# A change to a kernel

A Trainium2 kernel in Tile. Each change is traced through the code before it is run; then its result is given, and at the end why.

## The inputs

From the reference program:

~~~python
D_MODEL = 2048
BATCH = 1
SEQ = 512
DEPTH = 1
D_MIX = D_MODEL
D_FOURIER = D_MIX // 2
N_FOURIER_GROUPS = 4
FOURIER_GROUP = D_FOURIER // N_FOURIER_GROUPS
D_MLSTM = D_MIX - D_FOURIER
N_MLSTM_HEADS = 4
HEAD_V = D_MLSTM // N_MLSTM_HEADS
HEAD_QK = HEAD_V // 2
D_QK = N_MLSTM_HEADS * HEAD_QK
N_GATES = 4 * N_MLSTM_HEADS
D_IN = D_FOURIER + 2 * D_QK + 2 * D_MLSTM + N_GATES
CHUNK = 64
D_FF = 5632
CONV_W = 3
N_MOD = 6
EPS = 1e-6
M_INIT = -1e30
kernel_name = "hybrid_fnet_mlstm_convffn_adaln_block"
_drawn_inputs = setup_inputs
def setup_inputs(seed: int = 0) -> dict:
    key = jax.random.key(seed)
    ks = jax.random.split(key, 20)
    f32 = jnp.float32
    H = N_MLSTM_HEADS
    x = jax.random.normal(ks[0], (BATCH, SEQ, D_MODEL), f32)
    c = jax.random.normal(ks[1], (BATCH, D_MODEL), f32)
    w_ada = jax.random.normal(ks[2], (D_MODEL, N_MOD * D_MODEL), f32) * (0.5 * D_MODEL ** -0.5)
    b_ada = 0.02 * jax.random.normal(ks[3], (N_MOD * D_MODEL,), f32)
    norm1_w = 1.0 + 0.02 * jax.random.normal(ks[4], (D_MODEL,), f32)
    w_in = jax.random.normal(ks[5], (D_MODEL, D_IN), f32) * (D_MODEL ** -0.5)
    bi_f = -1.0 + 0.1 * jax.random.normal(ks[6], (H,), f32)
    bf_f = jnp.linspace(3.0, 6.0, H, dtype=f32) + 0.1 * jax.random.normal(ks[7], (H,), f32)
    bi_b = -1.0 + 0.1 * jax.random.normal(ks[8], (H,), f32)
    bf_b = jnp.linspace(3.0, 6.0, H, dtype=f32) + 0.1 * jax.random.normal(ks[9], (H,), f32)
    b_gates = jnp.concatenate([bi_f, bf_f, bi_b, bf_b])
    mlstm_norm_w = 1.0 + 0.02 * jax.random.normal(ks[10], (D_MLSTM,), f32)
    w_out = jax.random.normal(ks[11], (D_MIX, D_MODEL), f32) * (D_MIX ** -0.5)
    norm2_w = 1.0 + 0.02 * jax.random.normal(ks[12], (D_MODEL,), f32)
    w_up = jax.random.normal(ks[13], (D_MODEL, 2 * D_FF), f32) * (D_MODEL ** -0.5)
    w_conv = jax.random.normal(ks[14], (CONV_W, 2 * D_FF), f32) * (CONV_W ** -0.5)
    b_conv = 0.02 * jax.random.normal(ks[15], (2 * D_FF,), f32)
    w_down = jax.random.normal(ks[16], (D_FF, D_MODEL), f32) * (D_FF ** -0.5)
    norm_f_w = 1.0 + 0.02 * jax.random.normal(ks[17], (D_MODEL,), f32)
    return {"x": x, "c": c, "w_ada": w_ada, "b_ada": b_ada, "norm1_w": norm1_w,
            "w_in": w_in, "b_gates": b_gates, "mlstm_norm_w": mlstm_norm_w, "w_out": w_out,
            "norm2_w": norm2_w, "w_up": w_up, "w_conv": w_conv, "b_conv": b_conv,
            "w_down": w_down, "norm_f_w": norm_f_w}
def setup_inputs(seed=0):
    import zlib
    import numpy as np
    out = dict(_drawn_inputs(seed))
    spreads = {}
    factors = {'norm1_w': 8.0, 'mlstm_norm_w': 27.951, 'norm2_w': 8.0, 'b_conv': 8.0, 'norm_f_w': 8.182}
    for name, (base, spread) in spreads.items():
        noise = np.random.default_rng([zlib.crc32(name.encode()), seed]).standard_normal(out[name].shape)
        drawn = base * np.exp(spread * noise) if base else spread * noise
        out[name] = __import__('jax').numpy.asarray(drawn.astype(out[name].dtype))
    for name, factor in factors.items():
        out[name] = (out[name] * factor).astype(out[name].dtype)
    return out
~~~

## The kernel

This version passes the check below. Parts that the changes do not touch are left out, as marked.

~~~python
from contextlib import ExitStack
from functools import partial
import numpy as np
import concourse.bass as bass
import concourse.tile as tile
from concourse import mybir
from concourse._compat import with_exitstack
F32 = mybir.dt.float32
F32R = mybir.dt.float32r
I32 = mybir.dt.int32
AF = mybir.ActivationFunctionType
ALU = mybir.AluOpType
PSUM = bass.MemoryType.PSUM
P = 128
D = 2048
S = 512
KT = D // P
NH = 4
DK = 128
DV = 256
DFF = 5632
NF = DFF // P
EPS = 1e-6
NEG = -1e30
QSCALE = DK ** -0.5
KBLOCKS = [4, 4, 4, 4, 3]
NPLAIN = 6
# ... lines 28 to 33 stand in the diff
_o = 0
for _n, _w in (("bada", 96), ("n1", 16), ("n2", 16), ("nf", 16), ("bg", 1), ("mn", 8), ("c", 16)):
    VC[_n] = _o
    _o += _w
NVEC = _o
@with_exitstack
def block_kernel(ctx: ExitStack, tc: tile.TileContext, xT, vec, wada, wg, wqk, wv0, wvu,
                 wout, wup, wdown, cst, rmask, ftab, crow, cvec, outT):
    nc = tc.nc
    mm = nc.tensor.matmul
    const = ctx.enter_context(tc.tile_pool(name="const", bufs=1))
# ... lines 45 to 50 stand in the diff
    pX = px.enter_context(tc.tile_pool(name="pX", bufs=1, side="right"))
    mov = big.tile([P, 8 * 2048], F32R, name="mov")
    mov512 = mov.rearrange("p (i c) -> p i c", c=S)
    movt = mov.rearrange("p (t u h k c) -> p t u h k c", t=2, u=2, h=2, k=8)
    def T512(name, dt=F32):
        return tmp["p"].tile([P, S], dt, tag="t", name=name)
    vt = const.tile([P, NVEC], F32, name="vt")
    identr = const.tile([P, P], F32R, name="identr")
    ident = identr.bitcast(F32)
    def load_consts():
        nc.sync.dma_start(vt, vec)
        nc.scalar.activation(vcols("c", 0, KT), vcols("c", 0, KT), AF.Silu)
        ident0 = T512("ident0")
        nc.sync.dma_start(ident0[:, 0:P], cst[:, 0:P])
        nc.vector.tensor_copy(identr, ident0[:, 0:P])
    onesf = const.tile([P, P], F32, name="onesf")
    nc.vector.memset(onesf, 1.0)
# ... lines 68 to 72 left out
    S2 = const.tile([P, KT], F32, name="S2")
    A2 = const.tile([P, KT], F32, name="A2")
    G2 = const.tile([P, KT], F32, name="G2")
# ... lines 76 to 79 left out
    def raw_tile(src, w, name):
        r = wp.tile([P, 1024], F32, tag="raw", bufs=4, name=name)
        nc.sync.dma_start(r[:, :w], src)
        return r
    def split(src, w, name, into=None):
        if into is None:
            hi = wp.tile([P, 1024], F32R, tag="whi", name=name + "h")
            lo = wp.tile([P, 1024], F32R, tag="wlo", name=name + "l")
        else:
            hi, lo = into[:, 0:1024], into[:, 1024:2048]
        nc.scalar.activation(hi[:, :w], src, AF.Copy)
        nc.vector.tensor_tensor(lo[:, :w], src, hi[:, :w].bitcast(F32), op=ALU.subtract)
        return hi, lo
    def rsqrt_cols(dst, src, n, scale):
        v = tiny.tile([P, 8], F32, tag="rs_v", name="rs_v")
        y = tiny.tile([P, 8], F32, tag="rs_y", name="rs_y")
        z = tiny.tile([P, 8], F32, tag="rs_z", name="rs_z")
        v, y, z = v[:, :n], y[:, :n], z[:, :n]
        nc.vector.tensor_scalar(v, src, scale, EPS, op0=ALU.mult, op1=ALU.add)
        nc.vector.tensor_scalar(y.bitcast(I32), v.bitcast(I32), -0.5, float(0x5F3759DF), op0=ALU.mult, op1=ALU.add)
        for it in range(3):
            nc.vector.scalar_tensor_tensor(z, y, -0.5, y, op0=ALU.mult, op1=ALU.mult)
            nc.vector.tensor_tensor(z, z, v, op=ALU.mult)
            nc.vector.scalar_tensor_tensor(dst if it == 2 else y, z, 1.5, y, op0=ALU.add, op1=ALU.mult)
    def bcast_rows(ps, cols, put):
        dg = T512("dg")
        for j in range(cols.shape[1]):
            sl = slice(j * P, (j + 1) * P)
            nc.vector.tensor_scalar(dg[:, sl], ident, cols[:, j:j + 1], None, op0=ALU.mult)
            put(ps[:, sl], onesf, dg[:, sl], start=True, stop=True)
    ada = {"late": []}
    adaD = const.tile([P, 2, KT, 4], F32, name="adaD")
    def load_c(j):
        cr = T512("cr")
        nc.sync.dma_start(cr[0:1, :], crow[:, j * S:(j + 1) * S])
        return cr
    def silu_quarter(dst, ps, cr):
# ... lines 117 to 123 stand in the diff
            nc.vector.scalar_tensor_tensor(r, r, 1.0, sb, op0=ALU.mult, op1=ALU.mult, accum_out=part)
        else:
# ... lines 126 to 132 stand in the diff
            nc.scalar.activation(r, r, AF.Copy, accum_out=part)
    def ada_cols(dst, kind, mod, slot, k0, n, parts):
        ada_late(0)
        s = slice(k0, k0 + n)
        nc.vector.tensor_tensor(dst, adaD[:, slot, s, 0], adaD[:, slot, s, 1], op=ALU.add)
        for i in range(2, parts):
            nc.vector.tensor_tensor(dst, dst, adaD[:, slot, s, i], op=ALU.add)
        nc.vector.scalar_tensor_tensor(dst, dst, 0.0 if kind == "g" else 1.0, vcols("bada", mod * 16 + k0, n),
                                       op0=ALU.add, op1=ALU.add)
        if kind != "g":
            nc.vector.tensor_tensor(dst, dst, vcols(kind, k0, n), op=ALU.mult)
    bt = [None] * 16
    btl = [None] * 16
    def big_tiles(k):
        return mov512[:, k, :], mov512[:, KT + k, :]
    psm = ctx.enter_context(tc.tile_pool(name="psm", bufs=4, space=PSUM))
    pss = ctx.enter_context(tc.tile_pool(name="pss", bufs=4, space=PSUM))
    def side(name):
        return pss.tile([P, S], F32, tag="s", name=name)
    pa = ctx.enter_context(ExitStack())
    pst = pa.enter_context(ExitStack())
    pS = pst.enter_context(tc.tile_pool(name="pS", bufs=1))
    silb = pS.tile([P, D], F32, tag="silb", name="silb")
    ada.update(p=pS, n=8)
    o_t = [None] * 8
    def evac_o(ps, i):
        o_t[i] = pX.tile([P, S], F32, tag=f"x{8 + i}", name=f"o{i}")
        nc.scalar.activation(o_t[i], ps, AF.Copy)
    def evac_qk(ps, which, qk):
        hi, lo = qk[:, 2 * which, :], qk[:, 2 * which + 1, :]
        if which == 0:
            nc.scalar.activation(hi, ps, AF.Copy, scale=QSCALE)
            nc.vector.scalar_tensor_tensor(lo, ps, QSCALE, hi.bitcast(F32), op0=ALU.mult, op1=ALU.subtract)
        else:
            nc.scalar.activation(hi, ps, AF.Copy)
            nc.vector.tensor_tensor(lo, ps, hi.bitcast(F32), op=ALU.subtract)
    def evac_v(ps, t, v):
        nc.scalar.activation(v[:, 0, t, 0:DV], ps, AF.Copy)
        nc.vector.tensor_tensor(v[:, 1, t, 0:DV], ps, v[:, 0, t, 0:DV].bitcast(F32), op=ALU.subtract)
    def ones_cols(v):
        nc.vector.memset(v[:, 0, :, DV:258].bitcast(F32), 1.0)
        nc.vector.memset(v[:, 1, :, DV:258].bitcast(F32), 0.0)
    def kouter(pss_, wh, wl, k):
        for m, ps in enumerate(pss_):
            sl = slice(m * P, (m + 1) * P)
            mm(ps, wh[:, sl], bt[k], start=k == 0, stop=False)
            mm(ps, wh[:, sl], btl[k], start=False, stop=False)
            mm(ps, wl[:, sl], bt[k], start=False, stop=k == KT - 1)
# ... lines 181 to 187 stand in the diff
            for slot, (kind, m, dst) in enumerate(mods):
                for k in range(KT):
                    ada_unit(m, slot, k, u, S, sb, pool=shared)
                    if u == 3 and k == KT - 1:
                        ada_cols(dst, kind, m, slot, 0, KT, 4)
                    yield
    def pace(n):
        for _ in range(n):
            next(ada["g"], None)
    sideq = []
    def tick():
        while sideq:
            if next(sideq[0], None) is not None:
                return
            sideq.pop(0)
    def mtile(ps, src, korder, rh, rl, name, nk=KT):
        for _ in mtile_units(ps, src, korder, rh, rl, name, nk):
            pass
    def mtile_units(ps, src, korder, rh, rl, name, nk=KT, step=None):
        step = step or -(-nk // -(-nk // 8))
        for u0 in range(0, nk, step):
            n = min(step, nk - u0)
            r = raw_tile(src(u0, n), n * P, f"{name}_{u0}")
            wh, wl = split(r[:, :n * P], n * P, f"{name}_{u0}")
            for i in range(n):
                k = korder[u0 + i]
                sl = slice(i * P, (i + 1) * P)
                st, sp = u0 + i == 0, u0 + i == nk - 1
                mm(ps, wh[:, sl], rh[k], start=st, stop=False)
                mm(ps, wh[:, sl], rl[k], start=False, stop=False)
# ... lines 218 to 220 left out
            yield
    KORD = list(range(KT))
    def proj(i, name):
        ps = psm.tile([P, S], F32, tag="mm", name=name)
        mtile(ps, lambda u0, n: wqk[i, u0 // 8], KORD, bt, btl, name)
        pace(8)
# ... lines 227 to 230 left out
    def natural_unit(i, u, name):
        r = raw_tile(wvu[i, u], 1024, f"{name}_{u}")
        return split(r, 1024, f"{name}_{u}")
    def natural(i, name):
        bank = [psm.tile([P, S], F32, tag="mm", name=f"{name}{t}") for t in range(2)]
        acc = [bank[t // 2][:, t % 2 * DV:(t % 2 + 1) * DV] for t in range(4)]
        for u in range(4):
            wh, wl = natural_unit(i, u, name)
            if u == 0:
                for b in bank:
                    mm(b, zeros[:, 0:1].to_broadcast([P, P]), wh[:, 0:S], start=True, stop=False)
            for step, (t, k) in enumerate(token_order(4 * u, 4 * u + 4)):
                sw = slice((k - 4 * u) * DV, (k - 4 * u + 1) * DV)
                sl = slice(t * P, (t + 1) * P)
                mm(acc[t], bt[k][:, sl], wh[:, sw], start=False, stop=False)
                mm(acc[t], btl[k][:, sl], wh[:, sw], start=False, stop=False)
# ... lines 247 to 249 left out
            pace(4)
        return acc
    V0U = [0, 3, 6, 9, 12, 14, KT]
    def v0_unit(u):
        n = (V0U[u + 1] - V0U[u]) * 272
        r = raw_tile(wv0[:, V0U[u] * 272:V0U[u] * 272 + n], n, f"v0_{u}")
        return split(r[:, :n], n, f"v0_{u}")
    def natural_gates(first):
        acc = [psm.tile([P, S], F32, tag="mm", name=f"v0_{t}")[:, 0:272] for t in range(4)]
        for u in range(6):
            wh, wl = first[u] if u < len(first) else v0_unit(u)
            for t, k in token_order(V0U[u], V0U[u + 1]):
                sw = slice((k - V0U[u]) * 272, (k - V0U[u] + 1) * 272)
                sl = slice(t * P, (t + 1) * P)
                mm(acc[t], bt[k][:, sl], wh[:, sw], start=k == 0, stop=False)
                mm(acc[t], btl[k][:, sl], wh[:, sw], start=False, stop=False)
                mm(acc[t], bt[k][:, sl], wl[:, sw], start=False, stop=k == KT - 1)
            pace(3)
# ... lines 268 to 271 left out
    def load_x(k):
        x = (pS if 8 <= k < 13 else pX).tile([P, S], F32, tag=f"x{k}", name=f"x{k}")
        pinned(nc.sync.dma_start, x, xT[k])
        x_t.append(x)
    ssq1 = pS.tile([P, S], F32, tag="ssq", name="ssq1")
    def scale_tile(k):
# ... lines 278 to 294 left out
        else:
            sq = T512("sq")
# ... lines 297 to 306 left out
    g_ps = [side(f"g{i}") if i % 2 else psm.tile([P, S], F32, tag="mm", name=f"g{i}") for i in range(8)]
# ... lines 308 to 327 left out
    g_ps = [psm.tile([P, S], F32, tag="mm", name=f"h{i}") for i in range(4)] + [side("h4"), side("h5")]
# ... lines 329 to 337 left out
        raw = 0 < k < 13
# ... lines 339 to 360 left out
    bias = const.tile([P, 14], F32, name="bias")
# ... lines 362 to 387 left out
    pA = pa.enter_context(tc.tile_pool(name="pA", bufs=1))
    def G64(name):
        return pA.tile([P, 640], F32, tag="pb", bufs=8, name=name)[0:64, 0:S]
# ... lines 391 to 395 left out
        ada.update(p=pA, n=6)
        def unit(c, w, k, acc, first, pool):
            r = pA.tile([P, S], F32, tag="ar", bufs=ada["n"], name=f"wb{k}_{c}")[:, 0:w]
# ... lines 399 to 443 left out
    c2 = pA.tile([P, S], F32R, tag="c2", name="c2")
# ... lines 445 to 448 left out
        for dst, o in ((fr, 0), (ir, 64)):
# ... lines 450 to 452 left out
        nc.scalar.activation(e, e, AF.Exp, scale=-1.0)
# ... lines 454 to 478 left out
    def mlstm(h, qk, v, o):
        ph, pl = [], []
        for t in range(4):
# ... lines 482 to 486 left out
            hi = pA.tile([P, 640], F32R, tag="pb", bufs=8, name=f"ph{h}_{t}")
            lo = pA.tile([P, 640], F32R, tag="pb", bufs=8, name=f"pl{h}_{t}")
            ph.append(hi)
            pl.append(lo)
            for d in range(2):
                j0, j1 = (t * P, S) if d == 0 else (0, (t + 1) * P)
                w = j1 - j0
                dst = slice(0, w) if d == 0 else slice(640 - w, 640)
# ... lines 495 to 506 left out
        for j in range(4):
# ... lines 508 to 520 left out
            dn = tiny.tile([P, 2], F32, tag="dn", name="dn")
# ... lines 522 to 530 left out
            jk = tiny.tile([P, DV], F32, tag="jk", bufs=1, name="jk")
# ... lines 532 to 554 left out
    def gate_rows(acc):
# ... lines 556 to 563 left out
        rows = side("grows")
        mm(rows, grep, graw, start=True, stop=True)
# ... lines 566 to 576 left out
    for h in range(NH):
        qk_t = pA.tile([P, 4, S], F32R, tag="qk", name=f"qk{h}")
        v_t = pA.tile([P, 2, 4, 258], F32R, tag="v", name=f"v{h}")
        if h == 0:
            acc = natural_gates(v0_first)
            rows = gate_rows(acc)
# ... lines 583 to 603 left out
    def fourier_tables():
        th = pA.tile([P, 2048], F32R, tag="qk", name="th")
        tl = pA.tile([P, 2064], F32R, tag="v", name="tl")
        for o, w in ((0, 1024), (1024, 772)):
            r = raw_tile(ftab[:, o:o + w], w, f"ft{o}")
            nc.scalar.activation(th[:, o:o + w], r[:, :w], AF.Copy)
            nc.vector.tensor_tensor(tl[:, o:o + w], r[:, :w], th[:, o:o + w].bitcast(F32), op=ALU.subtract)
        ft.update(th=th, tl=tl)
        yield 1
    sideq.append(fourier_tables())
    def fourier(g, ufs):
        ub = []
        for t in range(2):
            uf = ufs[t]
            hi = pA.tile([P, 640], F32R, tag="pb", bufs=8, name="uh")
            lo = pA.tile([P, 640], F32R, tag="pb", bufs=8, name="ul")
            nc.scalar.activation(hi[:, :S], uf, AF.Copy)
            nc.vector.tensor_tensor(lo[:, :S], uf, hi[:, :S].bitcast(F32), op=ALU.subtract)
            ub.append((hi, lo))
        yield 1
        th, tl = ft["th"], ft["tl"]
        cs = []
        for dt in range(2):
            chi = pA.tile([P, 640], F32R, tag="pb", bufs=8, name="chi")
            clo = pA.tile([P, 640], F32R, tag="pb", bufs=8, name="clo")
            cv = [c[:, 0:516].rearrange("p (a k) -> p a k", a=2) for c in (chi, clo)]
            for c in cv:
                nc.vector.memset(c[:, :, 257:258].bitcast(F32), 0.0)
            for par, n in ((0, 129), (1, 128)):
                ps = side(f"F{g}_{dt}_{par}")
                sl = slice(par * DV + dt * P, par * DV + dt * P + P)
# ... lines 635 to 641 left out
                nc.scalar.activation(cv[0][:, :, par:257:2], pv, AF.Copy)
                nc.vector.tensor_tensor(cv[1][:, :, par:257:2], pv, cv[0][:, :, par:257:2].bitcast(F32), op=ALU.subtract)
            cs.append((chi, clo))
            yield 1
        out = []
        for n, (to, co) in enumerate(((256, 258), (0, 0), (128, 0))):
            ps = side(f"Y{g}_{n}")
# ... lines 649 to 654 left out
            out.append(ps)
        qs = T512("qs")
        nc.scalar.activation(qs[:, :258], out[0][:, :258], AF.Copy)
        for i, (f, b) in enumerate(((ALU.subtract, ALU.add), (ALU.add, ALU.subtract))):
# ... lines 659 to 662 left out
        yield 1
    for g in range(4):
        sideq.append(fourier(g, uf[g] or fold(g, natural(3 + g, f"un{g}"))))
    xa = [None] * 16
# ... lines 667 to 669 left out
    def mix_split(k):
        mh[k], ml[k] = (movt[:, :, k // 8, i, k % 8, :] for i in range(2))
        x = halves(mix[k])
        nc.scalar.activation(mh[k], x, AF.Copy)
        nc.vector.tensor_tensor(ml[k], x, mh[k].bitcast(F32), op=ALU.subtract)
    def load_xa(k):
        xa[k] = XA[k // 8][:, k % 8, :]
        nc.sync.dma_start(xa[k], xT[k])
    keep = ctx.enter_context(tc.tile_pool(name="keep", bufs=1, space=bass.MemoryType.DRAM))
    xkept = keep.tile([KT, P, S], F32, name="xkept")
    def wo_src(m):
        return lambda u0, n: wout[m, u0 // 8]
    def wo_tile(m):
        ps = psm.tile([P, S], F32, tag="mm", name=f"wo{m}")
        return ps, mtile_units(halves(ps), wo_src(m), KORD, mh, ml, f"wo{m}")
    while len(sideq) > 1:
        tick()
    for k in range(14):
        mix_split(k)
    first = [wo_tile(m) for m in range(4)]
    for _, g in first:
        next(g)
    while sideq:
        tick()
    mix_split(14)
    mix_split(15)
    px.close()
    px = ctx.enter_context(ExitStack())
    pX = px.enter_context(tc.tile_pool(name="pXA", bufs=1, side="right", reuse_waits="tile"))
    XA = [pX.tile([P, 8, S], F32, name=f"XA{u}") for u in range(2)]
    for k in range(3):
# ... lines 701 to 715 stand in the diff
            ps, g = wo_tile(m)
            for _ in g:
                pass
        if m + 3 < KT:
            load_xa(m + 3)
        pace(6)
        nc.vector.scalar_tensor_tensor(xa[m], ps, G1[:, m:m + 1], xa[m], op0=ALU.mult, op1=ALU.add)
# ... lines 723 to 743 stand in the diff
            wh, wl = ws[m][k // 8]
            sl = slice(k % 8 * P, (k % 8 + 1) * P)
# ... lines 746 to 834 stand in the diff
        wh, wl = w
        hi, lo = words[i]
        for k in range(nk):
            if k in steps:
                next(norm, None)
            sl = slice(off + k * P, off + (k + 1) * P)
            r = slice(at + k * 256, at + (k + 1) * 256)
            (partial(pinned, mm) if steps else mm)(ps, wh[:, sl], hi[:, r], start=start and k == 0, stop=False,
                                                   skip_group_check=not start)
            mm(ps, wh[:, sl], lo[:, r], start=False, stop=False, skip_group_check=not start)
            mm(ps, wl[:, sl], hi[:, r], start=False, stop=k == nk - 1, skip_group_check=not start)
    gkept = [keep.tile([2, 7, P, n * 256], F32, name=f"gkept{b}") for b, n in enumerate(KBLOCKS)]
    gplain = keep.tile([NPLAIN, 2, P, S], F32, name="gplain")
    kpairs = [(b, i) for b, n in enumerate(KBLOCKS) for i in range(n)]
    pr = ctx.enter_context(ExitStack())
# ... lines 850 to 858 stand in the diff
                nc.vector.tensor_tensor(dst, b, c[i0], op=ALU.add)
            else:
# ... lines 861 to 941 stand in the diff
    def part(b):
        return 1024 * (b % 2)
    def load_words(b):
        n = KBLOCKS[b] * 256
        for i in SEVEN:
            for h in range(2):
                nc.sync.dma_start(words[i][h][:, part(b):part(b) + n].bitcast(F32), gkept[b][h, i - 1])
    plain = [[slot(2 * i + h)[:, 1024:1024 + S] for i in range(NPLAIN)] for h in range(2)]
    def load_plain():
        for i in range(NPLAIN):
            for h in range(2):
                nc.sync.dma_start(plain[h][i].bitcast(F32), gplain[i, h])
    st = pR.tile([P, 8, 256], F32, tag="gst", name="spare")
    spare = [{i: st[:, 3 * j + n, :] for n, i in enumerate((1, 5, 6))} for j in range(2)]
    load_words(0)
    load_words(1)
    off = 0
    for b, nk in enumerate(KBLOCKS):
        w = 2 * nk * P
        for d in range(4):
            ws = weights([wdown[:, off + j * w:off + (j + 1) * w] for j in range(4)], w, f"dn{b}_{d}")
            off += 4 * w
            ps, c, rows = [{}, {}], [{}, {}], [None, None]
            for i, wt in zip(SEVEN, ws):
# ... lines 966 to 972 stand in the diff
                    product(a, i, wt, j * nk * P, nk, part(b), i in (1, 2, 5))
                    quarters(f"dn{b}_{m}", i, a, c[j], rows[j], nG2[:, m:m + 1], G2[:, m + 1:m + 2], spare[j])
            for j in range(2):
                for r in range(2):
                    nc.gpsimd.dma_start(xkept[4 * d + 2 * j + r], rows[j][r], accum_op=ALU.add)
        if b + 2 < len(KBLOCKS):
            load_words(b + 2)
        elif b + 2 == len(KBLOCKS):
            load_plain()
    pr.close()
    pz = ctx.enter_context(tc.tile_pool(name="pz", bufs=1, side="right", reuse_waits="tile"))
    xz = pz.tile([P, KT, S], F32, name="xz")
# ... lines 985 to 991 stand in the diff
        nc.scalar.activation(sq, x, AF.Square)
        if 0 < m < KT - 1:
            nc.gpsimd.tensor_tensor(ssq[:, t], ssq[:, t], sq, op=ALU.add)
        if m % 3 == 2:
            nc.scalar.activation(x, x, AF.Copy, scale=vcol("nf", m))
        return sqt
    def down(m, t=slice(0, S)):
        ps = psm.tile([P, S], F32, tag="mm", name=f"dz_{m}_{t.start}")[:, t]
        base = off + m * NPLAIN * P
        mtile(ps, lambda u0, n: wdown[:, base + u0 * P:base + (u0 + n) * P], list(range(NPLAIN)),
              [g[:, t] for g in plain[0]], [g[:, t] for g in plain[1]], f"dz_{m}_{t.start}", nk=NPLAIN)
        return ps
    for m in range(NWHOLE):
        ps = down(m)
        nc.vector.scalar_tensor_tensor(xa[m], ps, G2[:, m:m + 1], xa[m], op0=ALU.mult, op1=ALU.add)
        add_ssq(m, slice(0, S))
    for it, t in enumerate(TAIL):
        n = t.stop - t.start
        for m in range(NWHOLE, KT):
            ps = down(m, t)
            x = xa[m][:, t]
            nc.vector.scalar_tensor_tensor(x, ps, G2[:, m:m + 1], x, op0=ALU.mult, op1=ALU.add)
            sqt = add_ssq(m, t)
        rps = row_rstd(rstd_cols([ssq, sqt], t))
        rb = T512("rb")[:, t]
        nc.scalar.activation(rb, rps, AF.Copy)
        per = S // n
        for m in range(KT):
            if m % per == 0:
                y = T512("y")
            yt = y[:, m % per * n:(m % per + 1) * n]
            if m % 3 == 2:
                nc.gpsimd.tensor_tensor(yt, xa[m][:, t], rb, op=ALU.mult)
            else:
                nc.vector.scalar_tensor_tensor(yt, xa[m][:, t], vcol("nf", m), rps, op0=ALU.mult, op1=ALU.mult)
            if m % per == per - 1:
                eng = nc.sync if m // per % 2 == 0 or it == 0 else nc.scalar
                eng.dma_start(outT[m + 1 - per:m + 1, :, t].rearrange("m p t -> p m t"),
                              y.rearrange("p (m t) -> p m t", m=per) if per > 1 else y[:, None, 0:n])
def _tables():
    n = np.arange(256, dtype=np.float64)
    ke, ko = np.arange(0, 257, 2), np.arange(1, 256, 2)
    def ang(a, b, mod):
        r = np.outer(a, b) % mod
        return 2 * np.pi * r / mod
# ... lines 1037 to 1063 left out
def _pack(inp):
    f = lambda n: np.asarray(inp[n])
    C = np.ascontiguousarray
# ... lines 1067 to 1073 left out
    cvec = C(np.stack([cols(wc[0]), cols(wc[1]), cols(wc[2]), cols(f("b_conv"))], 1))
# ... lines 1075 to 1078 left out
    qk = lambda h: [t(q0 + h * P), t(k0 + h * P)]
    wg = C(wi[:, np.concatenate([t(o0, 1024)] + qk(0) + qk(1) + qk(2))]).reshape(KT, P, 1792)
    wqk = C(wi[:, np.concatenate(qk(3))].reshape(2, 8, P, 2, P).transpose(3, 0, 2, 1, 4)).reshape(2, 2, P, 1024)
# ... lines 1082 to 1087 left out
    rows = np.concatenate([t(1024, 1024)] + fr)
    wout = C(f("w_out")[rows].reshape(2, 8, P, KT, P).transpose(3, 0, 2, 1, 4)).reshape(KT, 2, P, 1024)
    wup = C(f("w_up").reshape(2, 8, P, 2 * NF, P).transpose(3, 0, 2, 1, 4)).reshape(2 * NF, 2, P, 1024)
# ... lines 1091 to 1102 left out
def kernel(**inputs):
# ... lines 1104 to 1109 left out
    outT = nc.dram_tensor("outT", (KT, P, S), F32, kind="ExternalOutput").ap()
# ... lines 1111 to 1113 left out
    got = np.asarray(r.results[0]["outT"])
    return np.ascontiguousarray(got.reshape(D, S).T)[None]
~~~

## The check

Each version is built for the chip and then run in the instruction-level simulator with its race detector on. The run must end, and the outputs must be finite and agree with the reference within bounds. A version can fail by a data race, a semaphore race, a deadlock, NaN or inf, wrong values, a read of memory that it has not written, or a refusal by the build. The simulator fills memory that was never written with NaN and refuses most reads of bytes that still belong to an earlier tile. Tile gives a tile its slot at its first write; tiles of one tag take their slots in the order in which the code first writes them, while other ready work may be reordered; a deadlock over slots is found when the kernel is built.

## Change 1, to the kernel above

~~~diff
--- before.py
+++ after.py
@@ -28,6 +28,7 @@
 FPLAIN = 2 * sum(KBLOCKS)
 SEVEN = (1, 2, 6, 5, 7, 3, 4)
 NWHOLE = 6
+EARLY = 3
 TAIL = [slice(0, 256), slice(256, 512)]
 HALVES = [slice(0, 256), slice(256, 512)]
 VC = {}
@@ -45,6 +46,7 @@
     big = ctx.enter_context(tc.tile_pool(name="big", bufs=1))
     wp = ctx.enter_context(tc.tile_pool(name="wp", bufs=3))
     tiny = ctx.enter_context(tc.tile_pool(name="tiny", bufs=4))
+    sbp = ctx.enter_context(tc.tile_pool(name="sbp", bufs=1))
     tmps = ctx.enter_context(ExitStack())
     tmp = {"p": tmps.enter_context(tc.tile_pool(name="tmp", bufs=6))}
     px = ctx.enter_context(ExitStack())
@@ -117,7 +119,10 @@
         mm(ps, onesf[0:1, :], cr[0:1, :], start=True, stop=True)
         nc.scalar.activation(dst, ps, AF.Silu)
     def ada_unit(mod, slot, k, u, w, sb, pool=None):
-        r = ada["p"].tile([P, w], F32, tag="ar", bufs=ada["n"], name=f"ad{mod}_{k}_{u}")
+        if "ring" in ada:
+            r = ada["ring"][k % 4]
+        else:
+            r = ada["p"].tile([P, w], F32, tag="ar", bufs=ada["n"], name=f"ad{mod}_{k}_{u}")
         nc.sync.dma_start(r, wada[mod, k, :, u * w:(u + 1) * w])
         part = adaD[:, slot, k, u:u + 1]
         if not ((k if w == S else u) % 2 if pool is None else pool):
@@ -126,7 +131,7 @@
             ada["pool"] = nc.gpsimd.tensor_tensor(r, r, sb, op=ALU.mult)
             ada["late"].append((r, part))
             if w == S:
-                ada_late(2)
+                ada_late(1 if "ring" in ada else 2)
     def ada_late(n):
         while len(ada["late"]) > n:
             r, part = ada["late"].pop(0)
@@ -181,7 +186,7 @@
     def ada_gen(mods, pool, n, shared=None):
         ada.update(p=pool, n=n)
         for u in range(4):
-            sb = pool.tile([P, S], F32, tag="sb", name=f"silu{u}")
+            sb = sbp.tile([P, S], F32, tag="sb", name=f"silu{u}")
             cq = side(f"cq{u}")
             bcast_rows(cq, vcols("c", 4 * u, 4), mm)
             nc.vector.tensor_copy(sb, cq)
@@ -701,15 +706,24 @@
         load_xa(k)
     for _, g in first:
         next(g, None)
-    def add_square(ssq, m, pool=False):
+    ada_late(0)
+    pa.close()
+    pC = ctx.enter_context(tc.tile_pool(name="pC", bufs=1, reuse_waits="tile"))
+    mov2 = pC.tile([P, 5 * 2048], F32R, name="mov2")
+    ring = pC.tile([P, 2048], F32, tag="m13", name="ring")
+    ada["ring"] = [ring[:, i * S:(i + 1) * S] for i in range(4)]
+    def slot(i):
+        return mov[:, i * 2048:(i + 1) * 2048] if i < 8 else mov2[:, (i - 8) * 2048:(i - 7) * 2048]
+    def add_square(ssq, m):
         sq = T512("sq")
         nc.scalar.activation(sq, xa[m], AF.Square)
         if ssq is None:
             return sq
         nc.vector.tensor_tensor(ssq, ssq, sq, op=ALU.add)
         return ssq
+    LAST = (13, 14, 15)
     ssq = None
-    for m in range(KT - 2):
+    for m in range(LAST[0]):
         if m < 4:
             ps = first[m][0]
         else:
@@ -723,21 +737,69 @@
         nc.sync.dma_start(xkept[m], xa[m])
         ssq = add_square(ssq, m)
     pace(4 * 64)
-    def held(i, name):
-        return pA.tile([P, 2048 + 16 * i], F32R, tag=("qk", "v")[i], name=name)
+    del ada["ring"]
     ws = {}
-    for m, into in ((14, held), (15, lambda i, name: None)):
-        ws[m] = [split(raw_tile(wout[m, u], 1024, f"wo{m}_{u}"), 1024, f"wo{m}_{u}", into(u, f"wh{m}_{u}"))
-                 for u in range(2)]
+    for m, into in zip(LAST, ((8, 9), (10, 11), (12, None))):
+        ws[m] = [split(raw_tile(wout[m, u], 1024, f"wo{m}_{u}"), 1024, f"wo{m}_{u}",
+                       into[u] and slot(into[u])) for u in range(2)]
+    cvt = pC.tile([P, 4, 2 * NF], F32, tag="cvt", name="cvt")
+    nc.sync.dma_start(cvt, cvec)
+    nc.vector.tensor_scalar(cvt[:, 0:3, 0:NF], cvt[:, 0:3, 0:NF], -1.0, None, op0=ALU.mult)
     sq = T512("sq")
     rb = T512("rb")
+    words = {1: (0, 1), 2: (2, 3), 3: (6, 7), 4: (4, 5), 5: (8, 9), 6: (10, 11)}
+    words = {i: tuple(slot(j) for j in w) for i, w in words.items()}
     def norm_half(t):
         rc = rstd_cols([ssq, sq], t, partial(pinned, mm))
         yield
         nc.vector.tensor_copy(rb[:, t], row_rstd(rc, partial(pinned, mm)))
         yield
+    def xblock(u, it):
+        return XA[u][:, :, HALVES[it]]
+    def blk(a):
+        return a.rearrange("p (k c) -> p k c", c=256)
+    GROUPS = [slice(0, 4), slice(4, 8)]
+    def words_of(i, b, sign, g):
+        hi, lo = (blk(w)[:, g] for w in words[i])
+        nc.scalar.activation(hi, b[:, g], AF.Copy, scale=sign)
+        nc.vector.scalar_tensor_tensor(lo, b[:, g], sign, hi.bitcast(F32), op0=ALU.mult, op1=ALU.subtract)
+    def norm2_group(u, it, g):
+        b = xblock(u, it)
+        nc.vector.tensor_tensor(b[:, g], b[:, g], rb[:, None, HALVES[it]].to_broadcast([P, 4, 256]), op=ALU.mult)
+        for k in range(8 * u + g.start, 8 * u + g.stop):
+            x = xa[k][:, HALVES[it]]
+            nc.scalar.activation(x, x, AF.Identity, scale=A2[:, k:k + 1], bias=S2[:, k:k + 1])
+    (b11, b12), (b21, b22) = ([xblock(u, it) for it in range(2)] for u in range(2))
+    def minus(dst, a, b, g):
+        nc.vector.tensor_tensor(dst[:, g], a[:, g], b[:, g], op=ALU.subtract)
+    def first_half():
+        for u, b in enumerate((b11, b21)):
+            for g in GROUPS:
+                norm2_group(u, 0, g)
+                words_of(1 + u, b, -1.0, g)
+    def second_half():
+        for g in GROUPS:
+            norm2_group(0, 1, g)
+            minus(b11, b12, b11, g)
+            words_of(5, b11, 1.0, g)
+        yield
+        for g in GROUPS:
+            norm2_group(1, 1, g)
+            minus(b12, b22, b12, g)
+            words_of(3, b22, -1.0, g)
+            minus(b22, b22, b11, g)
+            words_of(6, b22, 1.0, g)
+        yield
+        words[7] = (slot(12), pC.tile([P, 2048], F32R, tag="m13", name="m13"))
+        for g in GROUPS:
+            words_of(7, b12, -1.0, g)
+        for g in GROUPS:
+            minus(b21, b21, b22, g)
+            words_of(4, b21, 1.0, g)
+        yield
     norm = iter(())
-    for it, m in ((0, 14), (0, 15), (1, 15), (1, 14)):
+    half0 = None
+    for n, (it, m) in enumerate([(0, m) for m in LAST] + [(1, m) for m in reversed(LAST)]):
         t = HALVES[it]
         ps = psm.tile([P, S], F32, tag="mm", name=f"wo{m}_{it}")[:, t]
         for k in range(KT):
@@ -746,89 +808,64 @@
             pinned(mm, ps, wh[:, sl], mh[k][:, it], start=k == 0, stop=False)
             mm(ps, wh[:, sl], ml[k][:, it], start=False, stop=False)
             mm(ps, wl[:, sl], mh[k][:, it], start=False, stop=k == KT - 1)
-            if it and (m, k) in ((15, 5), (14, 1)):
-                next(norm, None)
+            if n == 3 and k in (4, 14):
+                next(norm)
+                if k == 14:
+                    first_half()
         x = xa[m][:, t]
         xc = T512("xc")[:, t]
         nc.vector.scalar_tensor_tensor(xc, ps, G1[:, m:m + 1], x, op0=ALU.mult, op1=ALU.add)
         nc.scalar.activation(x, xc, AF.Copy)
         nc.sync.dma_start(xkept[m, :, t], xc)
-        q = sq[:, t]
-        nc.scalar.activation(q, xc, AF.Square)
-        if (it, m) in ((0, 14), (1, 15)):
+        if n % 3 == 2:
+            nc.scalar.activation(sq[:, t], xc, AF.Square)
+            norm = norm_half(t)
+        else:
+            q = T512("sqa")[:, t]
+            nc.scalar.activation(q, xc, AF.Square)
             nc.vector.tensor_tensor(ssq[:, t], ssq[:, t], q, op=ALU.add)
-        if (it, m) == (0, 15):
-            norm = norm_half(t)
-    norm = norm_half(HALVES[1])
-    pa.close()
-    pC = ctx.enter_context(tc.tile_pool(name="pC", bufs=1, reuse_waits="tile"))
-    mov2 = pC.tile([P, 6 * 2048], F32R, name="mov2")
-    cvt = pC.tile([P, 4, 2 * NF], F32, tag="cvt", name="cvt")
-    nc.sync.dma_start(cvt, cvec)
-    nc.vector.tensor_scalar(cvt[:, 0:3, 0:NF], cvt[:, 0:3, 0:NF], -1.0, None, op0=ALU.mult)
-    def slot(i):
-        return mov[:, i * 2048:(i + 1) * 2048] if i < 8 else mov2[:, (i - 8) * 2048:(i - 7) * 2048]
-    words = {1: (0, 1), 2: (2, 3), 3: (6, 7), 4: (4, 5), 5: (8, 9), 6: (10, 11), 7: (12, 13)}
-    words = {i: tuple(slot(j) for j in w) for i, w in words.items()}
-    def xblock(u, it):
-        return XA[u][:, :, HALVES[it]]
-    def blk(a):
-        return a.rearrange("p (k c) -> p k c", c=256)
-    def words_of(i, b, sign):
-        hi, lo = (blk(w) for w in words[i])
-        nc.scalar.activation(hi, b, AF.Copy, scale=sign)
-        nc.vector.scalar_tensor_tensor(lo, b, sign, hi.bitcast(F32), op0=ALU.mult, op1=ALU.subtract)
-    def norm2_block(u, it):
-        b = xblock(u, it)
-        nc.vector.tensor_tensor(b, b, rb[:, None, HALVES[it]].to_broadcast([P, 8, 256]), op=ALU.mult)
-        for k in range(8 * u, 8 * u + 8):
-            x = xa[k][:, HALVES[it]]
-            nc.scalar.activation(x, x, AF.Identity, scale=A2[:, k:k + 1], bias=S2[:, k:k + 1])
-        return b
-    def second_half():
-        b12 = norm2_block(0, 1)
-        nc.vector.tensor_tensor(b11, b12, b11, op=ALU.subtract)
-        words_of(5, b11, 1.0)
-        b22 = norm2_block(1, 1)
-        words_of(3, b22, -1.0)
-        nc.vector.tensor_tensor(b12, b12, b22, op=ALU.subtract)
-        nc.vector.tensor_tensor(b22, b22, b11, op=ALU.subtract)
-        words_of(6, b22, 1.0)
-        words_of(7, b12, 1.0)
-        nc.vector.tensor_tensor(b21, b21, b22, op=ALU.subtract)
-        words_of(4, b21, 1.0)
-    b11 = norm2_block(0, 0)
-    words_of(1, b11, -1.0)
-    b21 = norm2_block(1, 0)
-    words_of(2, b21, -1.0)
-    nbank = [0]
-    def bank(name):
-        nbank[0] += 1
-        pool, tag = ((psm, "mm"), (pss, "s"))[nbank[0] % 2]
+    def bank(name, long=False):
+        pool, tag = (psm, "mm") if long else (pss, "s")
         return pool.tile([P, S], F32, tag=tag, name=name)[:, 0:256]
     rawp = {"p": None, "n": 0}
     def raw1024(name):
         rawp["n"] += 1
         if rawp["p"] is not None and rawp["n"] % 2:
-            return rawp["p"].tile([P, 1024], F32, tag="raw2", bufs=4, name=name)
+            return rawp["p"].tile([P, 1024], F32, tag="raw2", bufs=3, name=name)
         return wp.tile([P, 1024], F32, tag="raw", bufs=4, name=name)
+    def load(w, name, of, *more):
+        r = raw1024(name)[:, :w]
+        nc.sync.dma_start(r, of)
+        for o in more:
+            nc.gpsimd.dma_start(r, o, accum_op=ALU.add)
+        return r
+    def add(dst, a, b):
+        nc.vector.tensor_tensor(dst, a, b, op=ALU.add)
     def weights(srcs, w, name):
-        s11, s12, s21, s22 = srcs
-        def load(what, of):
-            r = raw1024(f"{name}{what}")[:, :w]
-            nc.sync.dma_start(r, of)
-            return r
-        a11, a12, a21, a22 = load("a", s11), load("b", s12), load("g", s21), load("d", s22)
+        a11, a12, a21, a22 = (load(w, f"{name}{c}", a) for c, a in zip("abgd", srcs))
         yield split(a11, w, f"{name}1")
         yield split(a12, w, f"{name}2")
         q5 = raw1024(f"{name}e")[:, :w]
-        nc.vector.tensor_tensor(q5, a21, a22, op=ALU.add)
-        nc.vector.tensor_tensor(a21, a21, a11, op=ALU.add)
-        nc.vector.tensor_tensor(a11, a11, q5, op=ALU.add)
+        add(q5, a21, a22)
+        add(a21, a21, a11)
+        add(a11, a11, q5)
         yield split(a11, w, f"{name}6")
         yield split(q5, w, f"{name}5")
         yield split(a21, w, f"{name}7")
-        nc.vector.tensor_tensor(a12, a12, a11, op=ALU.add)
+        add(a12, a12, a11)
+        yield split(a12, w, f"{name}3")
+        yield split(a22, w, f"{name}4")
+    def weights_early(srcs, w, name):
+        s11, s12, s21, s22 = srcs
+        yield split(load(w, f"{name}a", s11), w, f"{name}1")
+        yield split(load(w, f"{name}b", s12), w, f"{name}2")
+        yield split(load(w, f"{name}e", s21, s22), w, f"{name}5")
+        q7, a22, a12 = load(w, f"{name}g", s21, s11), load(w, f"{name}d", s22), load(w, f"{name}c", s12)
+        q6 = raw1024(f"{name}f")[:, :w]
+        add(q6, q7, a22)
+        yield split(q6, w, f"{name}6")
+        yield split(q7, w, f"{name}7")
+        add(a12, a12, q6)
         yield split(a12, w, f"{name}3")
         yield split(a22, w, f"{name}4")
     def product(ps, i, w, off, nk, at, start, steps=()):
@@ -850,9 +887,14 @@
     BANK = {1: "a", 2: "b", 6: "a", 5: "c", 7: "a", 3: "c", 4: "a"}
     def cv(i, ch):
         return cvt[:, i, ch:ch + 1]
-    def quarters(name, i, b, c, rows, g1=1.0, g2=1.0, spare=None):
+    def quarters(name, i, b, c, rows, g1=1.0, g2=1.0, spare=None, early=False):
         def copy(scale):
-            c[i] = spare[i] if spare else pC.tile([P, 256], F32, tag=f"c{i}", name=f"{name}c{i}")
+            if spare:
+                c[i] = spare[i]
+            elif i == 1:
+                c[i] = tiny.tile([P, 256], F32, tag="jk", bufs=1, name=f"{name}c1")
+            else:
+                c[i] = pR.tile([P, 256], F32, tag=f"c{i}", bufs=EARLY if i == 5 else 1, name=f"{name}c{i}")
             nc.scalar.activation(c[i], b, AF.Copy, scale=scale)
         def both(dst, i0, g):
             if isinstance(g, float):
@@ -861,81 +903,128 @@
                 nc.vector.scalar_tensor_tensor(dst, b, g, c[i0], op0=ALU.mult, op1=ALU.add)
         if i == 1 or i == 6:
             copy(g1)
+            if i == 6 and early:
+                nc.vector.tensor_tensor(c[6], c[6], c[5], op=ALU.add)
         elif i == 5:
             copy(g2)
+        elif i == 2 and early:
+            c[2] = pC.tile([P, 256], F32, tag="c2", bufs=EARLY, name=f"{name}c2")
+            both(c[2], 1, g1)
         elif i == 2:
             both(rows[0][:, 0:256], 1, g1)
         elif i == 7:
             both(rows[1][:, 256:S], 5, g2)
         elif i == 3:
             both(rows[0][:, 256:S], 6, g1)
+            if early:
+                nc.scalar.activation(rows[0][:, 0:256], c[2], AF.Copy)
         else:
             nc.scalar.activation(rows[1][:, 0:256], b, AF.Copy, scale=g2)
-    def up_tiles(f):
-        ws = weights([wup[ch, u] for ch in (f, NF + f) for u in range(2)], 1024, f"up{f}")
-        got, ps, c, rows = {}, {}, {}, None
-        for i in SEVEN if f else (1, 2, 5, 6, 7, 3, 4):
-            while i not in got:
-                got[SEVEN[len(got)]] = next(ws)
-            if BANK[i] not in ps:
-                ps[BANK[i]] = bank(f"up{f}{BANK[i]}")
-            if i == 2:
-                rows = [T512("cr") for _ in range(2)]
-            b = ps[BANK[i]]
-            product(b, i, got[i], 0, 8, 0, i in (1, 2, 5), {(0, 1): (4,), (0, 2): (4,)}.get((f, i), ()))
-            quarters(f"up{f}", i, b, c, rows)
+    class UpTile:
+        def __init__(self, f):
+            early = f < EARLY
+            self.f, self.name, self.early = f, f"up{f}", early
+            self.order = (1, 2, 5, 6, 7, 3, 4) if early else SEVEN
+            self.ws = (weights_early if early else weights)([wup[ch, u] for ch in (f, NF + f) for u in range(2)],
+                                                            1024, self.name)
+            self.got, self.ps, self.c, self.rows = {}, {}, {}, [None, None]
+        def words(self):
+            i = self.order[len(self.got)]
+            self.got[i] = next(self.ws)
+        def product(self, i, steps=()):
+            if BANK[i] not in self.ps or self.early and i == 3:
+                self.ps[BANK[i]] = bank(f"{self.name}{BANK[i]}{i}", i == 1)
+                start = True
+            else:
+                start = False
+            if i in (3 if self.early else 2, 7):
+                self.rows[i // 7] = T512("cr")
+            b = self.ps[BANK[i]]
+            product(b, i, self.got[i], 0, 8, 0, start, steps)
+            quarters(self.name, i, b, self.c, self.rows, early=self.early)
+        def post(self):
+            f, us = self.f, []
+            for half in range(2):
+                ch, r = half * NF + f, self.rows[half]
+                u = T512("u")
+                nc.scalar.activation(u, r, AF.Identity, bias=cv(3, ch), scale=cv(1, ch))
+                yield
+                nc.vector.scalar_tensor_tensor(u[:, 1:S], r[:, 0:S - 1], cv(0, ch), u[:, 1:S], op0=ALU.mult, op1=ALU.add)
+                nc.vector.scalar_tensor_tensor(u[:, 0:S - 1], r[:, 1:S], cv(2, ch), u[:, 0:S - 1], op0=ALU.mult,
+                                               op1=ALU.add)
+                us.append(u)
+                if half == 0:
+                    nc.scalar.activation(u, u, AF.Silu)
             yield
-        us = []
-        for half in range(2):
-            ch, r = half * NF + f, rows[half]
-            u = T512("u")
-            nc.scalar.activation(u, r, AF.Identity, bias=cv(3, ch), scale=cv(1, ch))
-            nc.vector.scalar_tensor_tensor(u[:, 1:S], r[:, 0:S - 1], cv(0, ch), u[:, 1:S], op0=ALU.mult, op1=ALU.add)
-            nc.vector.scalar_tensor_tensor(u[:, 0:S - 1], r[:, 1:S], cv(2, ch), u[:, 0:S - 1], op0=ALU.mult, op1=ALU.add)
-            us.append(u)
-        nc.scalar.activation(us[0], us[0], AF.Silu)
-        gate(f, *us)
-        yield
+            yield from gate(f, *us)
     gst = [None]
     def gate(f, a, v):
         if f >= FPLAIN:
             nc.vector.tensor_tensor(v, a, v, op=ALU.mult)
-            for i, w in enumerate(split(v, S, f"g{f}")):
-                nc.sync.dma_start(gplain[f - FPLAIN, i], w[:, :S].bitcast(F32))
+            hi = pR.tile([P, 1024], F32R, tag="gh", name=f"gh{f}")[:, 0:S]
+            nc.scalar.activation(hi, v, AF.Copy)
+            lo = v.bitcast(F32R)
+            nc.vector.tensor_tensor(lo, v, hi.bitcast(F32), op=ALU.subtract)
+            for i, w in enumerate((hi, lo)):
+                nc.sync.dma_start(gplain[f - FPLAIN, i], w.bitcast(F32))
             return
         if f % 2 == 0:
             gst[0] = pR.tile([P, 8, 256], F32, tag="gst", name=f"gst{f}")
         st = gst[0]
         nc.vector.scalar_tensor_tensor(st[:, 1:3, :] if f % 2 else st[:, 0:8:7, :], halves(a), -1.0, halves(v),
                                        op0=ALU.mult, op1=ALU.mult)
+        yield
         if f % 2 == 0:
             return
         n11, n21, n22, s4, s5, s6, s7, n12 = (st[:, i, :] for i in range(8))
         nc.vector.tensor_tensor(s5, n11, n12, op=ALU.subtract)
         nc.vector.tensor_tensor(s7, n22, n12, op=ALU.subtract)
+        yield
         nc.vector.scalar_tensor_tensor(s6, s5, -1.0, n22, op0=ALU.mult, op1=ALU.subtract)
         nc.vector.scalar_tensor_tensor(s4, n21, -1.0, s6, op0=ALU.mult, op1=ALU.subtract)
+        yield
         b, i = kpairs[f // 2]
         for j0, j1 in ((0, 4), (4, 7)):
-            n = (j1 - j0) * 256
-            for h, w in enumerate(split(st[:, j0:j1, :].rearrange("p i c -> p (i c)"), n, f"g{f}_{j0}")):
-                nc.sync.dma_start(gkept[b][h, j0:j1, :, i * 256:(i + 1) * 256].rearrange("i p c -> p i c"),
-                                  w[:, :n].bitcast(F32).rearrange("p (i c) -> p i c", c=256))
-    g = up_tiles(0)
-    next(g)
-    next(g)
-    second_half()
-    px.close()
-    pR = pr.enter_context(tc.tile_pool(name="pR", bufs=1, side="right", reuse_waits="tile"))
-    rawp["p"] = pR
-    for _ in g:
-        pass
-    ada["g"] = ada_gen([("g", 5, G2)], pR, 2, False)
-    for f in range(1, NF):
-        for _ in up_tiles(f):
+            hi = pR.tile([P, 1024], F32R, tag="gh", name=f"gh{f}_{j0}").rearrange("p (i c) -> p i c", c=256)[:, :j1 - j0, :]
+            part = st[:, j0:j1, :]
+            nc.scalar.activation(hi, part, AF.Copy)
+            yield
+            lo = part.bitcast(F32R)
+            nc.vector.tensor_tensor(lo, part, hi.bitcast(F32), op=ALU.subtract)
+            for h, w in enumerate((hi, lo)):
+                nc.gpsimd.dma_start(gkept[b][h, j0:j1, :, i * 256:(i + 1) * 256].rearrange("i p c -> p i c"),
+                                    w.bitcast(F32))
+            yield
+    tiles = [UpTile(f) for f in range(NF)]
+    steps = [(tiles[f], i) for f in range(EARLY) for i in (1, 2)] + [(tiles[f], 5) for f in range(EARLY)]
+    steps += [(tiles[f], i) for f in range(EARLY) for i in (6, 7, 3, 4)]
+    steps += [(t, i) for t in tiles[EARLY:] for i in t.order]
+    posts = []
+    seam = second_half()
+    AHEAD = 2
+    ahead = 0
+    for n, (t, i) in enumerate(steps):
+        while ahead < min(n + 1 + AHEAD, len(steps)):
+            steps[ahead][0].words()
+            ahead += 1
+        t.product(i, {0: (4,), 1: (6,)}.get(n, ()))
+        if n in (1, 3, 5):
+            next(seam)
+            if n == 5:
+                px.close()
+                pR = pr.enter_context(tc.tile_pool(name="pR", bufs=1, side="right", reuse_waits="tile"))
+                rawp["p"] = pR
+                ada["g"] = ada_gen([("g", 5, G2)], pR, 2, False)
+        for _ in range(2):
+            if posts and next(posts[0], "end") == "end":
+                posts.pop(0)
+        if i == 4:
+            posts.append(t.post())
+            if t.f >= 8:
+                pace(2)
+    for g in posts:
+        for _ in g:
             pass
-        if f > 1:
-            pace(2)
     pace(64)
     nG2 = const.tile([P, KT], F32, name="nG2")
     nc.vector.tensor_scalar(nG2, G2, -1.0, None, op0=ALU.mult)
@@ -966,7 +1055,7 @@
                 for j in range(2):
                     m = 4 * d + 2 * j
                     if BANK[i] not in ps[j]:
-                        ps[j][BANK[i]] = bank(f"dn{b}_{m}{BANK[i]}")
+                        ps[j][BANK[i]] = bank(f"dn{b}_{m}{BANK[i]}", i == 1)
                     if i == 2:
                         rows[j] = [T512("cr") for _ in range(2)]
                     a = ps[j][BANK[i]]
@@ -985,7 +1074,7 @@
     for m in range(KT):
         xa[m] = xz[:, m, :]
         nc.sync.dma_start(xa[m], xkept[m])
-    ssq = pC.tile([P, S], F32, tag="ssqf", name="ssqf")
+    ssq = pC.tile([P, 2048], F32, tag="m13", name="ssqf")[:, 0:S]
     def add_ssq(m, t):
         sqt = T512("sq") if m else ssq
         sq, x = sqt[:, t], xa[m][:, t]
~~~

### Trace

1. The diff, in order:
   - `EARLY = 3`, and a new pool `sbp` (bufs 1) that takes `sb` from the `ada_gen` pool.
   - `ada_unit` may use `ada["ring"][k % 4]`; the late depth is 1 with the ring.
   - `pa.close()` and `pC` move before the wo loop. `mov2` has 5 slots, and tag `m13` holds ring, then words 7, then `ssqf`.
   - The last three m (13, 14, 15) are done in halves, with weights in slots 8 to 12.
   - norm2 works in groups of four k, and words 7 changes sign.
   - `bank` picks psm or pss by `long`. `raw2` has 3 bufs. `weights_early` adds by DMA.
   - `quarters` moves c1 to tag `jk`, c2 to pC, and c5 and c6 to `pR`.
   - `UpTile`, interleaved steps and posts; `gate` splits in place through `gh`.

2. Space while XA lives, in bytes.
   - Before: big 65536, wp 40960, tmp 12288, pC 49152+1408+3072+2048 = 55680, XA 32768. Sum 207232.
   - After: big 65536, wp 40960, tmp 12288, sbp 2048, pC 40960+8192+1408+3072 = 53632, XA 32768. Sum 207232 again, with const and tiny the same (`jk` exists already at [P, DV]).
   - pR: raw2 12288, gst 8192, c5 3072, c6 1024, gh 4096, ar 4096, together 32768, which equals XA.
   - The pA phase only moves `sb`. The pS phase may gain 2 KiB; its total cannot be formed from the printed lines.

3. Does anything in pA outlive the earlier `pa.close()`? `ada_late(0)` flushes pending `ar` tiles before it, and `mh`, `ml` are in `mov`. `sb` is now in `sbp`, and the running generator meets `"ring" in ada` at its next unit. `held` is gone. Closed for the printed lines.

4. Can the ring be overwritten before its late sum?
   - With alternate units, k=1 is appended; k=3 is appended and pops 1; k=5 then loads ring[1].
   - If every unit goes to GpSimd, k pops k-1, and k+4 comes later.
   - At the wrap, k=15 is pending and is popped at k=1, before k=3 loads ring[3].
   - `ada_cols` starts with `ada_late(0)`, so nothing is pending when `pace(4 * 64)` has run a generator out and the ring key is deleted. The order holds.

5. Tail of the wo stage. The loop runs m=0..12, and `load_xa(m + 3)` reaches 15. `into[u] and slot(into[u])` gives 8 to 12, then None (whi/wlo). Trips are n=0..2 for half 0 with m=13,14,15 and n=3..5 for half 1 with 15,14,13.
   - ssq takes n=0, 1, 3, 4; `sq[:, t]` takes n=2 and n=5.
   - At n=3, k=4 and k=14 advance `norm_half` of half 0 to its `rb` copy, then `first_half()` runs.
   - It writes slots 0..3. By `movt` (t u h k c), slots 0..3 are token half 0, last read at n=2, while n=3..5 read 4..7. It normalises only columns 0:256 of xa, all written by n=2. Closed.

6. Second half. `norm` of half 1 advances at product n=0 k=4 and n=1 k=6, and `next(seam)` follows n=1, so `rb[:, 256:512]` is written first.
   - Seam 1 gives words 5 (slots 8, 9). Seam 2 after n=3 gives words 3 (6, 7) and 6 (10, 11). Seam 3 after n=5 gives words 7 (12, m13) and 4 (4, 5).
   - First reads: words 5 at n=6, words 6 at n=9, words 7 at n=10, words 3 at n=11, words 4 at n=12. All later.
   - Sign: b12 becomes b22-b12 and is scaled by -1.0, which is the old b12-b22. b22-b11 is taken with the new b11 as before. `px.close()` follows seam 3, the last XA read.

7. Algebra of the early tiles. e = s21+s22; q7 = s21+s11; q6 = q7+a22; a12+q6. These equal the old combinations, and the yield order 1,2,5,6,7,3,4 equals `self.order`. The accumulating load is issued from `nc.gpsimd`. The Trainium skill's DMA page makes accumulate SWDGE only and asks for a wait on the earlier DMA to the same bytes; both DMAs write tile `r`, so the framework inserts that wait.

8. Early banks: a = P1, later P1+P6, +P7, +P4. c6 = P1+P6 plus c5 = P5, and a fresh bank holds P3, so rows[0][256:] = P1+P6+P5+P3. The other tiles keep P5+P3 in bank c with c6 = P1+P6, the same value. `start` is true exactly at new banks, and each is its own PSUM bank, so by the skill's PSUM page no open group loses its bits. rows[0][0:256] is copied from c2 at i=3, before `post`.

9. Do slots deadlock?
   - psm: three long a banks of 4, so one stays for other users. b and c leave pss after their quarter.
   - Words: at step n, indices up to n+2 are split, three live, wp bufs 3; index n+2 waits only on product n-1, already issued. The wp slot of `ws[15][1]` ends at n=3 of the tail.
   - raw: indices 6 and 7 are issued at n=5 with `rawp` None, one tile each. Index 9 holds q7, a22, a12, q6, two per tag. `weights` holds five, at most three in raw2 (bufs 3), and all are split before the next tile's loads. Closed.
   - c1 (`jk`, bufs 1) is written at i=1 and read at i=2, adjacent in `steps`. c6 is written at 6 and read at 3 within one tile. c5 and c2 have three buffers for three tiles.

10. T512, 6 slots. A normal tile's post starts at the next i=1: cr, cr, u, u, and the next cr make 5. Worst start: tile 1 (odd) needs 11 nexts and gets 8 during tile 2, so tile 2's post begins at n=22. Live then are its two cr, tile 3's first cr, and two u: 5; the u1 convolution at n=24 frees the old cr before the i=7 tile at n=25. In the tail: ssq, sq, rb, xc, sqa make 5. Whether `rstd_cols` takes more stands in left out lines. Posts run in FIFO order, so `gst[0]` belongs to the right pair.

11. `gate` in place: hi is written from `part`, then lo overwrites `part` through `bitcast(F32R)`, same-index elementwise, and both are stored afterwards. s4 to s7 are complete before the first split (j 0..3), and group 4..7 touches indices 4..6 only. n12 (index 7) is not stored and is read earlier. `part` is local there, so the later `def part(b)` is untouched. `gh` (bufs 1) waits on its stores.

12. Tail users. `load_words` uses words[7][1] in m13. `ssqf` takes that tag after the last block's products. `plain` uses slots 0..11 only. The G2 generator gets 36 tiles x 2 = 72 paces for 64 units, then `pace(64)`. Names inside `UpTile` methods resolve to the enclosing function, and `pR` is bound at n=5, before c5 at n=6.

13. Weighing: no fault is found. The riskiest new access is the write of words 1 and 2 over `mov` during the half 1 matmuls; `mh[k][:, it]` with it=1 closes it, since those matmuls read slots 4..7. What remains is the unseen pS space and the unseen T512 use in `rstd_cols`. The forecast is a pass.

Verdict before the run: it passes the check (chance of passing: 79 in 100).

### Result

The version passed the check. It also gave the right result on a Trainium2 chip.

## Why change 1 passed

A near version deadlocked:

~~~text
DeadlockException: Deadlock detected!
Tile ad5_2_1_11655 (needed by I-11656, InstDMACopy from kernel.py::126) is waiting for a slot of tag 'ar' of pool 'pR' (bufs=2); all of that tag's slots are held by ad5_0_1_11411, ad5_1_1_11414.
Tile u_10836 (needed by I-10837, InstActivation from kernel.py::950) is waiting for a slot of tag 't' of pool 'tmp' (bufs=6); all of that tag's slots are held by cr_10319, cr_10466, cr_10563, cr_10710, cr_10807, u_10801.
Tile up16c1_11191 (needed by I-11192, InstActivation from kernel.py::898) is waiting for a slot of tag 'jk' of pool 'tiny' (bufs=1); all of that tag's slots are held by up15c1_10947.
[cut]
~~~

From that version to this one:

~~~diff
--- before.py
+++ after.py
@@ -132,5 +132,5 @@
             ada["late"].append((r, part))
             if w == S:
-                ada_late(2)
+                ada_late(1 if "ring" in ada else 2)
     def ada_late(n):
         while len(ada["late"]) > n:
@@ -1016,5 +1016,5 @@
                 rawp["p"] = pR
                 ada["g"] = ada_gen([("g", 5, G2)], pR, 2, False)
-        for _ in range(2 if n < 40 else 1):
+        for _ in range(2):
             if posts and next(posts[0], "end") == "end":
                 posts.pop(0)
~~~

The tightest place is the six-slot tag `t` shared by `cr` and `u`. By its yields an even tile's `post` needs 5 `next` calls and an odd one 11 (below `FPLAIN`): 16 per two tiles, against 14 steps. `for _ in range(2)` supplies 28, so from tile 2 on each post finishes within the following tile (tile 1's, delayed by the short early tail, ends at n=22 in tile 3), and at most five slots are live. The near version supplied one per step from n=40, or 14 for 16, so the first-in-first-out backlog grew. The message lists five `cr` and `u_10801` holding all six slots while `u_10836` waits. Counting the steps, this is likely tile 12's second `u` at n=102, with one row of tile 12 and both rows of tiles 13 and 14 held. The first `u` is kept for `gate`, which needs the second; the remaining row of tile 12 is read only after it. The `ar` and `jk` waits are likely consequences.

`ada_late(1 if "ring" in ada else 2)` stops another fault. With alternating units and depth 2, k=5 reloads `ring[1]` before k=1 is summed, giving wrong values. This was not run: the build stopped first, and `shared` for that generator is not printed. After `del ada["ring"]` both versions use 2. The rule comes from the code and the message.

The trace in hindsight. The forecast was right. Step 10 decided it, with step 4 closing the ring. Step 10 is false in "the u1 convolution at n=24": tile 2's post gets one `next` at n=22 and two at n=23, so that convolution is issued at n=23; five live slots stands. Step 9 is false in "indices 6 and 7 are issued at n=5": `ahead` runs to n+2, so index 6 is issued at n=4 and only index 7 at n=5; both still find `rawp` None, so its conclusion stands. Its "post starts at the next i=1" holds, but the steady rate (28 calls for 16) was not counted, and step 13 named a different riskiest access. The pass settles for the check the doubts about pS space and T512 use in `rstd_cols`, which rested on left-out lines; steps 3 and 4 also leaned on unprinted generator lines. The chip run was right too.

To carry over. When work is deferred to generators advanced a fixed number of times per step, count the calls each needs over a full period against those supplied, and count the shared slots a backlog would hold. For a ring reused by index, check that the deferred reader is issued before the reload.
